# Odd mixer: reduction and scaling of the S5 input `u` on the vector engine, with new staging buffers in the arena

A Trainium2 kernel in raw Bass, reviewed for correctness before it was run.

## The reference

~~~python
import math
import jax, jax.numpy as jnp
from jax import lax
import numpy as np
D_MODEL = 2048
BATCH = 1
SEQ = 256
DEPTH = 2
N_EVEN = (DEPTH + 1) // 2
N_ODD = DEPTH // 2
HEAD_DIM = 128
FOX_HEADS = (D_MODEL // 2) // HEAD_DIM
RET_HEADS = (D_MODEL // 2) // HEAD_DIM
FOX_WIDTH = FOX_HEADS * HEAD_DIM
RET_WIDTH = RET_HEADS * HEAD_DIM
Q_BLOCK = 128
RET_CHUNK = 128
S5_WIDTH = D_MODEL // 2
S5_GROUP = 16
S5_GROUPS = S5_WIDTH // S5_GROUP
S5_STATE = 64
CONV_WIDTH = D_MODEL // 2
CONV_K = 3
MEM_LEN = 256
XA_HEADS = 4
XA_HEAD_DIM = 128
XA_WIDTH = XA_HEADS * XA_HEAD_DIM
D_FF = 4 * D_MODEL
EVEN_IN = 3 * FOX_WIDTH + FOX_HEADS + 4 * RET_WIDTH
ODD_IN = S5_WIDTH + 3 * CONV_WIDTH
MIX_OUT = FOX_WIDTH + RET_WIDTH
EPS = 1e-6
ROPE_BASE = 10000.0
kernel_name = 'hybrid_fox_retnet_s5_shortconv_trunk'
F32 = jnp.float32
def rmsnorm(x, g):
    xf = x.astype(F32)
    y = xf * lax.rsqrt(jnp.mean(xf * xf, axis=-1, keepdims=True) + EPS)
    return (y * g.astype(F32)).astype(x.dtype)
def to_heads(t, n_heads):
    b, l, _ = t.shape
    return t.reshape(b, l, n_heads, -1).transpose(0, 2, 1, 3)
def fox_attention(q, k, v, f_logit):
    b, h, l, d = q.shape
    nq = l // Q_BLOCK
    c = jnp.cumsum(jax.nn.log_sigmoid(f_logit.astype(F32)), axis=1).transpose(0, 2, 1)
    qb = q.reshape(b, h, nq, Q_BLOCK, d).transpose(2, 0, 1, 3, 4)
    cb = c.reshape(b, h, nq, Q_BLOCK).transpose(2, 0, 1, 3)
    kpos = jnp.arange(l)
    scale = d ** -0.5
    def block(args):
        qi, ci, i = args
        s = jnp.einsum('bhqd,bhkd->bhqk', qi, k, preferred_element_type=F32) * scale
        s = s + ci[..., None] - c[:, :, None, :]
        qpos = i * Q_BLOCK + jnp.arange(Q_BLOCK)
        s = jnp.where(qpos[:, None] >= kpos[None, :], s, -jnp.inf)
        p = jax.nn.softmax(s, axis=-1)
        return jnp.einsum('bhqk,bhkd->bhqd', p.astype(v.dtype), v)
    o = lax.map(block, (qb, cb, jnp.arange(nq)))
    return o.transpose(1, 0, 3, 2, 4).reshape(b, l, h * d)
def rotary(t):
    d = t.shape[-1]
    l = t.shape[2]
    half = d // 2
    inv = ROPE_BASE ** (-jnp.arange(half, dtype=F32) / half)
    ang = jnp.arange(l, dtype=F32)[:, None] * inv[None, :]
    cos, sin = jnp.cos(ang), jnp.sin(ang)
    t1 = t[..., :half].astype(F32)
    t2 = t[..., half:].astype(F32)
    return jnp.concatenate([t1 * cos - t2 * sin, t1 * sin + t2 * cos], axis=-1).astype(t.dtype)
def retention(q, k, v):
    b, h, l, d = q.shape
    cs = RET_CHUNK
    n = l // cs
    q = rotary(q)
    k = rotary(k) * (d ** -0.5)
    log_g = jnp.log1p(-jnp.exp2(-5.0 - jnp.arange(h, dtype=F32)))
    pos = jnp.arange(cs, dtype=F32)
    diff = pos[:, None] - pos[None, :]
    dmask = jnp.where(diff >= 0, jnp.exp(log_g[:, None, None] * jnp.maximum(diff, 0.0)), 0.0)
    zeta = jnp.exp(log_g[:, None] * (cs - 1 - pos)[None, :])
    xi = jnp.exp(log_g[:, None] * (pos + 1)[None, :])
    g_chunk = jnp.exp(log_g * cs)
    qc = q.reshape(b, h, n, cs, d)
    kc = k.reshape(b, h, n, cs, d)
    vc = v.reshape(b, h, n, cs, d)
    s = jnp.einsum('bhnid,bhnjd->bhnij', qc, kc, preferred_element_type=F32) * dmask[None, :, None]
    o_intra = jnp.einsum('bhnij,bhnje->bhnie', s, vc.astype(F32))
    kv = jnp.einsum('bhnjd,hj,bhnje->nbhde', kc.astype(F32), zeta, vc.astype(F32))
    def step(r, kv_n):
        return g_chunk[None, :, None, None] * r + kv_n, r
    _, r_prev = lax.scan(step, jnp.zeros_like(kv[0]), kv)
    o_cross = jnp.einsum('bhnid,nbhde->bhnie', qc.astype(F32), r_prev) * xi[None, :, None, :, None]
    o = (o_intra + o_cross).reshape(b, h, l, d)
    mu = jnp.mean(o, axis=-1, keepdims=True)
    var = jnp.mean(jnp.square(o - mu), axis=-1, keepdims=True)
    o = (o - mu) * lax.rsqrt(var + EPS)
    return o.transpose(0, 2, 1, 3).reshape(b, l, h * d)
def s5_mixer(u, a_re, a_im, b_re, b_im, c_re, c_im, d_skip, log_step, w_glu):
    bsz, l, _ = u.shape
    uf = u.astype(F32).reshape(bsz, l, S5_GROUPS, S5_GROUP)
    lam = lax.complex(jnp.minimum(a_re.astype(F32), -1e-4), a_im.astype(F32))
    step = jnp.exp(log_step.astype(F32))
    a_bar = jnp.exp(lam * step)
    b_bar = ((a_bar - 1.0) / lam)[..., None] * lax.complex(b_re.astype(F32), b_im.astype(F32))
    bu = jnp.einsum('blgc,gpc->blgp', uf.astype(jnp.complex64), b_bar)
    a_seq = jnp.broadcast_to(a_bar, (l,) + a_bar.shape)
    def combine(e1, e2):
        a1, b1 = e1
        a2, b2 = e2
        return a1 * a2, a2 * b1 + b2
    states = jax.vmap(lambda bu_b: lax.associative_scan(combine, (a_seq, bu_b), axis=0)[1])(bu)
    c_mat = lax.complex(c_re.astype(F32), c_im.astype(F32))
    y = jnp.einsum('blgp,gcp->blgc', states, c_mat).real + d_skip.astype(F32) * uf
    y = y.reshape(bsz, l, S5_WIDTH)
    g = jax.nn.gelu(y)
    return (g * jax.nn.sigmoid(g @ w_glu.astype(F32))).astype(u.dtype)
def short_conv_mixer(h, gate_b, gate_c, conv_w):
    z = gate_c * h
    rhs = conv_w[:, None, :].astype(z.dtype)
    y = lax.conv_general_dilated(z, rhs, window_strides=(1,), padding=[(CONV_K - 1, 0)],
                                 dimension_numbers=('NWC', 'WIO', 'NWC'),
                                 feature_group_count=z.shape[-1])
    return gate_b * y
def even_mixer(xn, w_in, b_forget, w_out):
    proj = xn @ w_in
    cuts = [FOX_WIDTH, 2 * FOX_WIDTH, 3 * FOX_WIDTH, 3 * FOX_WIDTH + FOX_HEADS,
            3 * FOX_WIDTH + FOX_HEADS + RET_WIDTH, 3 * FOX_WIDTH + FOX_HEADS + 2 * RET_WIDTH,
            3 * FOX_WIDTH + FOX_HEADS + 3 * RET_WIDTH]
    fq, fk, fv, ff, rq, rk, rv, rg = jnp.split(proj, cuts, axis=-1)
    fox = fox_attention(to_heads(fq, FOX_HEADS), to_heads(fk, FOX_HEADS), to_heads(fv, FOX_HEADS), ff + b_forget)
    ret = retention(to_heads(rq, RET_HEADS), to_heads(rk, RET_HEADS), to_heads(rv, RET_HEADS))
    ret = (jax.nn.silu(rg.astype(F32)) * ret).astype(xn.dtype)
    return jnp.concatenate([fox.astype(xn.dtype), ret], axis=-1) @ w_out
def odd_mixer(xn, w_in, a_re, a_im, b_re, b_im, c_re, c_im, d_skip, log_step, w_glu, conv_w, w_out):
    proj = xn @ w_in
    cuts = [S5_WIDTH, S5_WIDTH + CONV_WIDTH, S5_WIDTH + 2 * CONV_WIDTH]
    u, h, gb, gc = jnp.split(proj, cuts, axis=-1)
    ssm = s5_mixer(u, a_re, a_im, b_re, b_im, c_re, c_im, d_skip, log_step, w_glu)
    conv = short_conv_mixer(h, gb, gc, conv_w).astype(xn.dtype)
    return jnp.concatenate([ssm, conv], axis=-1) @ w_out
def cross_attention(xn, memn, wq, wkv, wo):
    b, l, _ = xn.shape
    m = memn.shape[1]
    q = (xn @ wq).reshape(b, l, XA_HEADS, XA_HEAD_DIM)
    k, v = jnp.split(memn @ wkv, 2, axis=-1)
    k = k.reshape(b, m, XA_HEADS, XA_HEAD_DIM)
    v = v.reshape(b, m, XA_HEADS, XA_HEAD_DIM)
    s = jnp.einsum('blhd,bmhd->bhlm', q, k, preferred_element_type=F32) * (XA_HEAD_DIM ** -0.5)
    p = jax.nn.softmax(s, axis=-1)
    o = jnp.einsum('bhlm,bmhd->blhd', p.astype(v.dtype), v).reshape(b, l, XA_WIDTH)
    return o @ wo
def sq_relu_mlp(xn, w1, w2):
    return jnp.square(jax.nn.relu(xn @ w1)) @ w2
def setup_inputs(seed: int = 0) -> dict:
    key = jax.random.key(seed)
    ks = jax.random.split(key, 32)
    def nrm(k, shape, scale):
        return jax.random.normal(k, shape, F32) * scale
    def gain(k, shape):
        return 1.0 + 0.05 * jax.random.normal(k, shape, F32)
    n_idx = jnp.arange(S5_STATE, dtype=F32)
    a_im0 = jnp.broadcast_to(math.pi * n_idx, (N_ODD, S5_GROUPS, S5_STATE))
    return {
        'x': nrm(ks[0], (BATCH, SEQ, D_MODEL), 1.0),
        'mem': nrm(ks[1], (BATCH, MEM_LEN, D_MODEL), 1.0),
        'norm_mix': gain(ks[2], (DEPTH, D_MODEL)),
        'norm_xattn': gain(ks[3], (DEPTH, D_MODEL)),
        'norm_mlp': gain(ks[4], (DEPTH, D_MODEL)),
        'norm_mem': gain(ks[5], (D_MODEL,)),
        'norm_final': gain(ks[6], (D_MODEL,)),
        'ab_w_in': nrm(ks[7], (N_EVEN, D_MODEL, EVEN_IN), D_MODEL ** -0.5),
        'ab_b_forget': 3.0 + 0.1 * jax.random.normal(ks[8], (N_EVEN, FOX_HEADS), F32),
        'ab_w_out': nrm(ks[9], (N_EVEN, MIX_OUT, D_MODEL), MIX_OUT ** -0.5),
        'cd_w_in': nrm(ks[10], (N_ODD, D_MODEL, ODD_IN), D_MODEL ** -0.5),
        's5_a_re': -0.5 + 0.01 * jax.random.normal(ks[11], (N_ODD, S5_GROUPS, S5_STATE), F32),
        's5_a_im': a_im0 + 0.01 * jax.random.normal(ks[12], (N_ODD, S5_GROUPS, S5_STATE), F32),
        's5_b_re': nrm(ks[13], (N_ODD, S5_GROUPS, S5_STATE, S5_GROUP), (2 * S5_GROUP) ** -0.5),
        's5_b_im': nrm(ks[14], (N_ODD, S5_GROUPS, S5_STATE, S5_GROUP), (2 * S5_GROUP) ** -0.5),
        's5_c_re': nrm(ks[15], (N_ODD, S5_GROUPS, S5_GROUP, S5_STATE), (2 * S5_STATE) ** -0.5),
        's5_c_im': nrm(ks[16], (N_ODD, S5_GROUPS, S5_GROUP, S5_STATE), (2 * S5_STATE) ** -0.5),
        's5_d': nrm(ks[17], (N_ODD, S5_GROUPS, S5_GROUP), 1.0),
        's5_log_step': jax.random.uniform(ks[18], (N_ODD, S5_GROUPS, S5_STATE), F32,
                                          minval=math.log(1e-3), maxval=math.log(1e-1)),
        's5_w_glu': nrm(ks[19], (N_ODD, S5_WIDTH, S5_WIDTH), S5_WIDTH ** -0.5),
        'conv_w': nrm(ks[20], (N_ODD, CONV_K, CONV_WIDTH), CONV_K ** -0.5),
        'cd_w_out': nrm(ks[21], (N_ODD, MIX_OUT, D_MODEL), MIX_OUT ** -0.5),
        'xa_wq': nrm(ks[22], (DEPTH, D_MODEL, XA_WIDTH), D_MODEL ** -0.5),
        'xa_wkv': nrm(ks[23], (DEPTH, D_MODEL, 2 * XA_WIDTH), D_MODEL ** -0.5),
        'xa_wo': nrm(ks[24], (DEPTH, XA_WIDTH, D_MODEL), XA_WIDTH ** -0.5),
        'mlp_w1': nrm(ks[25], (DEPTH, D_MODEL, D_FF), D_MODEL ** -0.5),
        'mlp_w2': nrm(ks[26], (DEPTH, D_FF, D_MODEL), D_FF ** -0.5),
    }
def reference(x, mem, norm_mix, norm_xattn, norm_mlp, norm_mem, norm_final,
              ab_w_in, ab_b_forget, ab_w_out, cd_w_in,
              s5_a_re, s5_a_im, s5_b_re, s5_b_im, s5_c_re, s5_c_im, s5_d, s5_log_step, s5_w_glu,
              conv_w, cd_w_out, xa_wq, xa_wkv, xa_wo, mlp_w1, mlp_w2):
    memn = rmsnorm(mem, norm_mem)
    h = x
    for layer in range(DEPTH):
        xn = rmsnorm(h, norm_mix[layer])
        if layer % 2 == 0:
            e = layer // 2
            mix = even_mixer(xn, ab_w_in[e], ab_b_forget[e], ab_w_out[e])
        else:
            o = layer // 2
            mix = odd_mixer(xn, cd_w_in[o], s5_a_re[o], s5_a_im[o], s5_b_re[o], s5_b_im[o],
                            s5_c_re[o], s5_c_im[o], s5_d[o], s5_log_step[o], s5_w_glu[o],
                            conv_w[o], cd_w_out[o])
        h = h + mix.astype(h.dtype)
        xa = cross_attention(rmsnorm(h, norm_xattn[layer]), memn, xa_wq[layer], xa_wkv[layer], xa_wo[layer])
        h = h + xa.astype(h.dtype)
        ff = sq_relu_mlp(rmsnorm(h, norm_mlp[layer]), mlp_w1[layer], mlp_w2[layer])
        h = h + ff.astype(h.dtype)
    return rmsnorm(h, norm_final)
_drawn_inputs = setup_inputs
def setup_inputs(seed=0):
    import zlib
    import numpy as np
    out = dict(_drawn_inputs(seed))
    spreads = {}
    factors = {'norm_xattn': 8.0,
     'norm_mem': 5.629,
     'ab_b_forget': 23.907,
     's5_a_re': 64.0,
     's5_a_im': 47.704,
     's5_b_re': 64.0,
     's5_b_im': 64.0,
     's5_c_re': 64.0,
     's5_c_im': 64.0,
     's5_log_step': 56.36}
    for name, (base, spread) in spreads.items():
        noise = np.random.default_rng([zlib.crc32(name.encode()), seed]).standard_normal(out[name].shape)
        drawn = base * np.exp(spread * noise) if base else spread * noise
        out[name] = __import__('jax').numpy.asarray(drawn.astype(out[name].dtype))
    for name, factor in factors.items():
        out[name] = (out[name] * factor).astype(out[name].dtype)
    return out
~~~

## The kernel before

This version passed the check below.

Parts that the change does not touch are left out, as marked.

~~~python
from contextlib import ExitStack
import concourse.bass as bass
import numpy as np
from concourse import mybir
F32 = mybir.dt.float32
F32R = mybir.dt.float32r
BF16 = mybir.dt.bfloat16
I32 = mybir.dt.int32
ACT = mybir.ActivationFunctionType
ALU = mybir.AluOpType
AX = mybir.AxisListType
P = 128
D = 2048
L = 256
TOK = L // P
NB = 512
BLOCKS = D // NB
FF = 4 * D
EPS = 1e-6
HD = 128
HALVES = 8
RING = 4
CHUNK = 1024
CHUNKS = FF // CHUNK
G, GC, ST = 64, 16, 64
Q = G // 2
T8 = 8
J = L // T8
GW = T8 * GC
NEG = -1.0e30
MIX, XAT, MLP, MEM = 0, 32, 64, 96
# ... lines 32 to 62 left out
Q_ORDER = [(0, 0), (1, 0), (2, 0), (0, 1), (1, 1), (2, 1), (3, 0), (3, 1)]
Q_DONE = [Q_ORDER.index((hh, 1)) + 1 for hh in range(4)]
UNIT_BLOCKS = {"full": 1, "wide": 1, "pair": 2, "seq": 2, "mixed": 4, "heads": 2, "query": 2}
STEP_RATES = {"half": 32, "unit": 4, "block": 8, "hid": 4}
def trunk(nc, x, mem, norm_mix, norm_xattn, norm_mlp, norm_mem, norm_final, ab_w_in, ab_b_forget,
# ... lines 68 to 71 left out
    with ctx:
        def sb(name, shape, dt=F32):
            return ctx.enter_context(nc.sbuf_tensor(name, shape, dt))
        def sem(name):
            return ctx.enter_context(nc.semaphore(name))
# ... lines 77 to 95 left out
        kvk = sb("kvk", [P, 4, L])
        kvv = sb("kvv", [P, TOK, NB])
        A_SIZE = 11200
        arena = sb("arena", [P, A_SIZE])
        def view(at, n, pattern=None, p=P, **sizes):
            assert at + n <= A_SIZE
            a = arena[0:p, at:at + n]
            return a.rearrange(pattern, **sizes) if pattern else a
        memt = view(0, 4096, "p (t n) -> p t n", t=TOK)
        grow = view(4096, 128)
        crow = view(4224, 128)
        mrow = view(4352, 128)
        s5row = view(4352, 128)
        s5b = view(4480, 1024, "p (r q c) -> p r q c", r=2, q=Q)
        s5c = view(5504, 1024, "p (r q c) -> p r q c", r=2, q=Q)
        pw = view(6528, 576, "p (r k q) -> p r k q", r=2, k=9)
        pb = view(7104, 512, "p (r k q) -> p r k q", r=2, k=8)
        par = view(2048, 16 * 32, "p (k q) -> p k q", k=16)
        craw = view(1024, 1024, "p (r t k) -> p r t k", r=2, t=4)
        ptmp = view(2560, 512, "p (k q) -> p k q", k=16)
        etab = view(1024, 1024, "p (b q r w) -> p b q r w", b=2, q=2, r=2)
        vtmp = view(2048, 288)
        gtmp = view(2336, 288)
        vtmp2 = view(2624, 288)
        gtmp2 = view(4192, 288)
        vtmp3 = view(2912, 288)
        ksb = view(3200, 240, p=2 * 2 * GC)
        same = view(3440, GC, p=2 * 2 * GC)
        vlast, glast = (view(at_, 64, "p (a q c) -> p a q c", a=2, q=2) for at_ in (3456, 3520))
        skip = view(3680, 256, "p (k c) -> p k c", p=2 * 2 * GC, k=16)
        fac = view(8192, 2048, "p (b f q r w) -> p b f q r w", b=2, f=2, q=2, r=2)
        fput = [view(8192 + 512 * v, 512) for v in range(3)]
        cz = [view(at_, 576, "p (q r w) -> p q r w", q=2, r=2) for at_ in (7616, 10240)]
        eb = view(10816, 256, "p (b q r w) -> p b q r w", b=2, q=2, r=2)
        nat = view(0, 1024, "p (t n) -> p t n", t=TOK)
        hid = view(0, 1024, "p (b n) -> p b n", b=4)
        rot = view(1024, 1024, "p (t n) -> p t n", t=TOK)
        rtmp = view(2048, 1024, "p (a t h n) -> p a t h n", a=2, t=TOK, h=4)
        qT = view(3072, 1024, "p (h n) -> p h n", h=4)
        kT = view(4096, 1024, "p (h n) -> p h n", h=4)
        vn = view(5120, 1024, "p (t n) -> p t n", t=TOK)
        gate = view(6144, 1024, "p (t n) -> p t n", t=TOK)
        ro = view(7168, 1024, "p (t n) -> p t n", t=TOK)
        pr = view(8192, 1024, "p (b n) -> p b n", b=2)
        pT = view(9216, 1024, "p (b n) -> p b n", b=2)
        dec = view(10240, 768, "p (h n) -> p h n", h=2)
        fbias = [view(at_, 4 * 384, "p (h n) -> p h n", h=4) for at_ in (1024, 6144)]
        stat = sb("stat", [P, 8, 6])
        mv = sb("mv", [P, 8, 2])
        kst_nat = view(10176, 1024, "p (t n) -> p t n", t=TOK)
        kst = view(10176, 1024)
        trit = sb("trit", [P, L])
        lgt = sb("lgt", [P, 4, TOK, 8])
        idle = view(8192, L)
        wff = view(0, 2048, "p (k n) -> p k n", k=16)
        wf2 = yt[0][:, 0, :].rearrange("p (k n) -> p k n", n=16)
        zT16 = sb("zT16", [16, L])
        twin = sb("twin", [16, 8])
        YB, Y_FIRST = 4, 12
        CB = J // T8
        SCAN_STEPS = T8 - 1 + 2 * (CB - 1)
        UT0 = view(0, 2112, "p (r q j) -> p r q j", r=2, q=Q)
        UT = UT0[:, :, :, 1:J + 1]
        S = view(2112, 2048, "p (r j q) -> p r j q", r=2, q=Q)
        row4 = view(4160, L)
        srow = view(4416, L, "p (i j) -> p i j", i=T8)
        usum = [view(4672 + L * v, L) for v in range(2)]
        uT = view(9408, 1024, "p (b i j) -> p b i j", b=4, i=T8)
        Yc = view(4160, 1024, "p (b i n) -> p b i n", p=2 * J, b=YB, i=T8)
        ETb = [view(5184, 1024, "p (q r w) -> p q r w", q=4, r=2),
               kvv[:, :, :].rearrange("p t n -> p (t n)").rearrange("p (q r w) -> p q r w", q=4, r=2)]
        ETb.append(view(8384, 1024, "p (q r w) -> p q r w", q=4, r=2))
        Tc = [t.rearrange("p (s q w) -> p s q w", s=2, q=2) for t in (
            view(5184, 512), view(5696, 512), kvk[:, 0:2].rearrange("p h n -> p (h n)"),
            kvk[:, 2:4].rearrange("p h n -> p (h n)"))]
        CAb = [yt[n][:, 4 * b:4 * b + 4, :].rearrange("p k n -> p (k n)").bitcast(F32)
               .rearrange("p (q r s w) -> p q r s w", q=2, r=2, s=2) for n in range(2) for b in range(2)]
        rc = [view(at_, 512) for at_ in (4160, 4672)]
        a8x = view(10432, 512, "p (r k q) -> p r k q", r=2, k=T8)
        hn = view(6336, 1024, "p (t n) -> p t n", t=TOK)
        zT = view(7360, 1024, "p (k n) -> p k n", k=4)
        cv = view(8384, 1024, "p (k n) -> p k n", k=4)
        a8 = sb("a8", [P, 2, T8, Q])
        onat = view(9408, 1024, "p (t n) -> p t n", t=TOK)
        yy = view(6336, 2048, "p (t n) -> p t n", t=TOK)
        sg = view(4096, 2048, "p (t n) -> p t n", t=TOK)
        gfin = view(6144, 2048)
        fin = view(2048, 4096, "p (t n) -> p t n", t=TOK)
        acc = ctx.enter_context(nc.psum_tensor("acc", [P, 4, NB], F32))
        tp = ctx.enter_context(nc.psum_tensor("tp", [P, 2, NB], F32))
        at = ctx.enter_context(nc.psum_tensor("at", [P, 2, NB], F32))
        fb_d = nc.dram_tensor("fb_d", [GC, Q, 2, P], F32, kind="Internal").ap()
        fp_d = nc.dram_tensor("fp_d", [T8, Q, 2, P], F32, kind="Internal").ap()
        et_d = nc.dram_tensor("et_d", [P, Q, 2, GW], F32, kind="Internal").ap()
        ca_d = nc.dram_tensor("ca_d", [P, Q, 2, 144], F32, kind="Internal").ap()
        k_d = nc.dram_tensor("k_d", [GC, G, 240], F32, kind="Internal").ap()
        u_d = nc.dram_tensor("u_d", [2, Q * GC, L], F32, kind="Internal").ap()
        r_d = nc.dram_tensor("r_d", [1, L], F32, kind="Internal").ap()
        kv_d = nc.dram_tensor("kv_d", [2, P, 1024], F32, kind="Internal").ap()
        t_d = nc.dram_tensor("t_d", [P, G, GW], F32, kind="Internal").ap()
        c_d = nc.dram_tensor("c_d", [8, L], F32, kind="Internal").ap()
        y_d = nc.dram_tensor("y_d", [2, L, Q * GC], F32, kind="Internal").ap()
        raw_first, mem_first, idle_set = sem("raw_first"), sem("mem_first"), sem("idle_set")
        tail_done, tail_add, tail_sq = sem("tail_done"), sem("tail_add"), sem("tail_sq")
        raw_landed = [sem(f"raw_landed{s}") for s in range(RING)]
        hi_ready = sem("hi_ready")
        lo_ready = sem("lo_ready")
        half_used = sem("half_used")
        acc_free = [sem(f"acc_free{p}") for p in range(2)]
        tp_full = sem("tp_full")
        tp_free = [sem(f"tp_free{b}") for b in range(2)]
        at_full = sem("at_full")
        at_free = [sem(f"at_free{b}") for b in range(2)]
        hi_put = sem("hi_put")
        hid_relu, hid_sq, hid_ready = (sem(n) for n in ("hid_relu", "hid_sq", "hid_ready"))
        wide_done = sem("wide_done")
        ssq_ready = sem("ssq_ready")
        var_ready, sd_ready, rstd_ready = sem("var_ready"), sem("sd_ready"), sem("rstd_ready")
        rot_ready = sem("rot_ready")
        hi_in, kv_out, kv_in = sem("hi_in"), sem("kv_out"), sem("kv_in")
        act_step, dve_step, pool_step = sem("act_step"), sem("dve_step"), sem("pool_step")
        cst = {n: sem(f"ld_{n}") for n in ("id", "cst", "grow", "mrow", "mem", "x", "s5", "ff", "tri", "skip", "gf")}
        dec_in = [sem(f"dec_in{b}") for b in range(2)]
        q_ready = sem("q_ready")
        rstd8 = sem("rstd8")
        mem_in = [sem(f"mem_in{b}") for b in range(BLOCKS)]
        x_in = [sem(f"x_in{b}") for b in range(BLOCKS)]
        gain_ready = sem("gain_ready")
        sm_max, sm_p = sem("sm_max"), sem("sm_p")
        ro_stat, ro_ready = sem("ro_stat"), sem("ro_ready")
        ff_hi, ff_split, ff_z, ff_log, ff_act = (sem(n) for n in ("ff_hi", "ff_split", "ff_z", "ff_log", "ff_act"))
        c_ready = sem("c_ready")
        c_out, c_in, fb_ready = sem("c_out"), [sem(f"c_in{g}") for g in range(2)], sem("fb_ready")
        sm_exp = sem("sm_exp")
# ... lines 230 to 239 left out
        ksb_zero = sem("ksb_zero")
        u_out = sem("u_out")
        r_out, r_in, r_ready, u_ready = (sem(n) for n in ("r_out", "r_in", "r_ready", "u_ready"))
        u_in, et_in = [sem(f"u_in{s}") for s in range(2)], [sem(f"et_in{b}") for b in range(3)]
        ca_in = [sem(f"ca_in{b}") for b in range(4)]
# ... lines 245 to 256 left out
        E_UNITS = [("rq", 0), ("rk", 0), ("rv", 0), ("rg", 0), ("rq", 1), ("rk", 1), ("rv", 1),
                   ("rg", 1), ("fq", 0), ("fk", 0), ("fv", 0), ("fq", 1), ("fk", 1), ("fv", 1)]
        FW = 1024
        E_COL = {"fq": 0, "fk": FW, "fv": 2 * FW, "rq": 3 * FW + 8, "rk": 4 * FW + 8,
                 "rv": 5 * FW + 8, "rg": 6 * FW + 8}
        O_UNITS = [("u", 0), ("u", 1), ("h", 0), ("gc", 0), ("gb", 0), ("h", 1), ("gc", 1), ("gb", 1)]
        O_KIND = ["wide", "heads"] + 6 * ["full"]
        O_COL = {"u": 0, "h": 1024, "gb": 2048, "gc": 3072}
        OUT_ORDER = (2, 3, 0, 1)
        TAB_CHUNKS = (3, 4, 5, 6)
        FACTOR_T, STORE_T = (0, 2, 4), 16
        DVE_T = [32 + 6 * k - 2 for k in range(16)]
        CHUNK_T = [32 + 6 * k + 1 for k in range(16)]
        ROWS_T, SIN_T = 8, 29
        X8_T, SCAN_T, Y_T = 25, 39, 53
        SCALE = float(HD) ** -0.5
# ... lines 273 to 280 left out
        OB = 4 + 14 + 4 + 2 + 4 + 8 * CHUNKS - 1
# ... lines 282 to 297 left out
        def last_parts(q0):
            return ([s5b[:, r, q0:q0 + 2, :] for r in range(2)],
                    [pb[:, r, T8 - 1, q0:q0 + 2].unsqueeze(2).to_broadcast([P, 2, GC]) for r in range(2)])
        def half_weights(t, kind, i):
            if kind in ("heads", "query"):
# ... lines 303 to 310 left out
        def _(sp):
# ... lines 312 to 359 left out
            def factor_loads(s):
# ... lines 361 to 371 left out
                if (s - 28) % 6 == 0 and 0 <= k < 16:
# ... lines 373 to 377 left out
                    for f, v in enumerate((fb_d, fp_d)):
                        rows = v[:, 2 * k:2 * k + 2].rearrange("m q r w -> m (q r w)").unsqueeze(0 if f else 1)
                        sp.dma_start(fac[:, k % 2, f].rearrange("p q r w -> p (q r w)"),
                                     rows.to_broadcast([GC, T8, 512])).then_inc(f_in[k % 2], 16)
            def mlp(layer, apart=()):
                def step(c, first=False, t0=None):
# ... lines 384 to 436 left out
            def s5_loads(s):
# ... lines 438 to 445 left out
                for k in (s - Y_T - 4, s - Y_T - 3):
                    if 0 <= k < 16:
                        b = k % 4
                        if k == 0:
                            sp.wait_ge(t_out, 16 * T8)
                            for c in range(2):
                                sp.wait_ge(ca_out[c], 16 * 8)
# ... lines 453 to 1049 left out
        def _(act):
# ... lines 1051 to 1424 left out
            def s5_slots(t):
# ... lines 1426 to 1432 left out
                if 0 <= k < 16:
# ... lines 1434 to 1436 left out
                    at_copy(lambda bank: [
                        (Yc[:, b, :, q * GC:(q + 1) * GC], bank[2 * J * q:2 * J * (q + 1), 0:GW]
                         .rearrange("p (i c) -> p i c", i=T8)) for q in range(2)])
                    n = p.n["at"] - 1
                    act.wait_ge(at_free[n % 2], n // 2 + 1)
                    act.dma_start(y_d.rearrange("s (j i) n -> (s j) i n", i=T8)[
                        :, :, 2 * GC * k:2 * GC * (k + 1)], Yc[:, b]).then_inc(y_out[b], 16)
            def odd_slots(o, i):
# ... lines 1445 to 1449 left out
                if prev and i == (2 if prev[0] == "gb" else 3):
                    if prev[0] == "h":
                        scaled(hn, 4)
                    elif prev[0] == "gb":
                        if prev[1] == 0:
                            act.wait_ge(u_out, 32)
                        scaled(onat, 4)
                if prev and prev[0] == "gc" and i == 5:
# ... lines 1458 to 1539 left out
        def _(dve):
# ... lines 1541 to 1588 left out
            def mean_square(m):
                dve.wait_ge(ssq_ready, 4 * (m + 1))
                link(dve.tensor_reduce(nrm[:, 2, 0:2], ssq[:, :, :], AX.X, ALU.add))
                dve.tensor_scalar(nrm[:, 0, 0:2], nrm[:, 2, 0:2], 1.0 / D, EPS, ALU.mult, ALU.add)\
                   .then_inc(var_ready, 1)
            def inverse_root(dst, w, count, at_=0):
                dve.wait_ge(sd_ready, count)
                ms, sd, r, e = (nrm[:, k, at_:at_ + w] for k in range(4))
                link(dve.reciprocal(r, sd))
                link(dve.tensor_tensor(e, r, r, ALU.mult))
# ... lines 1599 to 1679 left out
            def softmax_max(causal, scale=None, row=None, ahead=0):
# ... lines 1681 to 1692 left out
                else:
                    for t in range(TOK):
                        c = slice(t * L, (t + 1) * L)
                        last = dve.tensor_reduce(smx[:, m % 2, 2, t:t + 1], at[:, n % 2, c], AX.X, ALU.max)
                    link(last)
                if row is None:
# ... lines 1699 to 1751 left out
            def even_slots(e, i):
# ... lines 1753 to 1760 left out
                if e == 1 and i == 1:
                    n = p.n["at"]
                    dve.wait_ge(at_full, n + 1)
                    dve.tensor_reduce(zT16[:, :], at[0:16, n % 2, :].rearrange("p (a n) -> p n a", a=2), AX.X,
                                      ALU.add).then_inc(at_free[n % 2], 1)
                if e == 0 and i == 1:
# ... lines 1767 to 1869 left out
            def mlp(layer, m, next_row, final, params=None, tables=None):
                n_wide = p.n["at"]
                p.bump("at", 2)
                def hidden_sum(hh, wide=False):
                    if wide and hh < 2:
                        n = n_wide + hh
                        dve.wait_ge(at_full, n + 1)
                        dve.tensor_reduce(hid[:, hh, :], at[:, n % 2, :].rearrange("p (a n) -> p n a", a=2), AX.X,
                                          ALU.add).then_inc(at_free[n % 2], 1)
                        return
# ... lines 1880 to 1884 left out
                    bank = acc[:, 2 * par_ + hh % 2, :]
                    ins = dve.tensor_reduce(hid[:, hh, :], bank.rearrange("p (a n) -> p n a", a=2), AX.X, ALU.add)
                    if hh % 2:
                        ins.then_inc(acc_free[par_], 1)
# ... lines 1889 to 1936 left out
                step(True, False, params)
                with dve.Fori(0, trips) as r:
                    p.enter(r, dict(STEP_RATES))
                    step(False, False)
                    p.leave(trips)
                for k in range(len(apart)):
                    step(False, False, tables, 32 * k)
                step(False, True)
            def xq_first(i):
                if i == 2:
                    add_block(3, 1, 0)
                if i == 3:
                    lo_parts(xt, 12, XAT)
                if i == 5:
                    mean_square(2)
                if i == 6:
                    rms(2, root_count(2))
            attention_and_out(0, xq_first, 2, MLP)
            mlp(0, 3, MIX + 16, False, s5_params, re_tables)
            p.bump("at", 3 + 16 + 2)
            def convolve(g):
                n = p.n["tp"]
                for b in range(2):
                    dve.wait_ge(tp_free[(n + b) % 2], (n + b) // 2 + 1)
                for s in range(3):
                    for k in range(4):
                        w = gain[:, 112 + (2 - s) * 8 + 4 * g + k:112 + (2 - s) * 8 + 4 * g + k + 1]
                        if s == 0:
                            last = dve.tensor_scalar(cv[:, k, :], zT[:, k, :], w, None, ALU.mult)
                        else:
                            last = dve.scalar_tensor_tensor(
                                out=cv[:, k, s:], in0=zT[:, k, 0:L - s], scalar=w, in1=cv[:, k, s:],
                                op0=ALU.mult, op1=ALU.add)
                    link(last)
                p.bump("tp", 2)
            S5 = S.rearrange("p r (c i) q -> p r c i q", i=T8)
            def advance(now, before, re, im, shape):
                t1, t2 = (v[:, 0:2 * shape[0] * Q].rearrange("p (r n q) -> p r n q", r=2, q=Q) for v in rc)
                dve.tensor_tensor(t1, before, re, ALU.mult)
                for r in range(2):
                    last = dve.tensor_tensor(t2[:, r], before[:, 1 - r], im[:, r], ALU.mult)
                link(last)
                link(dve.tensor_tensor(t1, t1, t2, ALU.add))
                return dve.tensor_tensor(now, now, t1, ALU.add)
            def scan(m):
                if m == 0:
                    dve.tensor_scalar(a8x[:, 0], a8[:, 1], -1.0, None, ALU.mult)
                    link(dve.tensor_copy(a8x[:, 1], a8[:, 1]))
                    for n in (at_before_x + 6, at_before_x + 7):
                        dve.wait_ge(at_free[n % 2], n // 2 + 1)
                if m < T8 - 1:
                    i = m + 1
                    wide = [P, 2, CB, Q]
                    last = advance(S5[:, :, :, i, :], S5[:, :, :, i - 1, :],
                                   a8[:, 0, 0, :].unsqueeze(1).unsqueeze(1).to_broadcast(wide),
                                   a8x[:, :, 0, :].unsqueeze(2).to_broadcast(wide), (CB,))
                else:
                    c = (m - T8 + 1) // 2 + 1
                    r = slice(0, T8 // 2) if (m - T8 + 1) % 2 == 0 else slice(T8 // 2, T8)
                    wide = [P, 2, T8 // 2, Q]
                    last = advance(S5[:, :, c, r], S5[:, :, c - 1, T8 - 1, :].unsqueeze(2).to_broadcast(wide),
                                   a8[:, 0, r].unsqueeze(1).to_broadcast(wide), a8x[:, :, r], (T8 // 2,))
                if m == SCAN_STEPS - 1:
                    last.then_inc(scan_ready, 1)
                else:
                    link(last)
            def u_block(g, hh):
                both = usum[hh % 2]
                back = 1 if g == 0 else 2 - hh // 2
                par_ = parity(p, back)
                if g == 0 and hh < 2:
                    n = at_before_u + hh
                    dve.wait_ge(at_full, n + 1)
                    bank = at[:, n % 2, :]
                else:
                    dve.wait_ge(*((wide_done, 2) if g == 0 and hh == 2 else
                                  (half_used, p.at("half", hh - 3 if g else 0))))
                    bank = acc[:, 2 * par_ + hh % 2, :]
                total = dve.tensor_reduce(both, bank.rearrange("p (a n) -> p n a", a=2), AX.X, ALU.add)
                if g == 0 and hh < 2:
                    total.then_inc(at_free[n % 2], 1)
                    dve.wait_ge(at_free[n % 2], n // 2 + 1)
                elif hh % 2:
                    total.then_inc(acc_free[par_], 1)
                    wait_freed(dve, p, back)
                else:
                    link(total)
                if hh == 0:
                    dve.wait_ge(*((u_out, 16) if g else (r_ready, 1)))
                dve.tensor_tensor(uT[:, hh], both.rearrange("p (j i) -> p i j", i=T8), srow, ALU.mult)\
                   .then_inc(u_ready, 1)
            def odd_slots(o, i):
                t = 8 * o + i
                if o == 0:
                    pair_slots(i, MIX + 16, 13)
                    if i == 6:
                        mean_square(4)
                    if i == 7:
                        rms(4, root_count(4))
                if o == 1 and i == 1:
                    for hh in range(4):
                        u_block(0, hh)
                if o == 2 and i < 4:
                    u_block(1, i)
                prev = O_UNITS[o - 1] if 1 <= o <= 8 else None
                if prev and prev[0] == "gc" and i == 3:
                    dve.wait_ge(half_used, p.at("half"))
                    wait_freed(dve, p, 2)
                    par_ = parity(p, 1)
                    for tt in range(TOK):
                        last = dve.scalar_tensor_tensor(
                            out=hn[:, tt, :], in0=acc[:, 2 * par_ + tt, :], scalar=rstd[:, 4, tt:tt + 1],
                            in1=hn[:, tt, :], op0=ALU.mult, op1=ALU.mult)
                    last.then_inc(acc_free[par_], 1)
                if prev and prev[0] == "gc" and i == 6:
                    convolve(prev[1])
                if prev and prev[0] == "gb" and i == 4:
                    n = p.n["tp"]
                    for b in range(2):
                        dve.wait_ge(tp_full, n + b + 1)
                        dve.tensor_tensor(cv[:, 2 * b:2 * b + 2, :], tp[:, (n + b) % 2, :].rearrange(
                            "p (k n) -> p k n", k=2), cv[:, 2 * b:2 * b + 2, :], ALU.mult).then_inc(gb_prod, 1)
                if prev and prev[0] == "gb" and i == 5:
                    lo_parts(yt, 8 + 4 * prev[1], src=cv)
                if 0 <= t - SCAN_T < SCAN_STEPS:
                    scan(t - SCAN_T)
            for o in range(8):
                unit(O_KIND[o], lambda i, o=o: odd_slots(o, i))
            def conv_adds(i, n):
                if i in (0, 3):
                    add_block(n + i // 2, 2 - i // 2, 0 if i else -2)
            unit("pair", lambda i: odd_slots(8, i))
            def conv_out_slots(i):
                odd_slots(9, i)
                conv_adds(i, 0)
                if i == 7:
                    lo_parts(xt, 0)
            unit("pair", conv_out_slots)
            def open_gate(b, block):
                c = slice(b * NB, (b + 1) * NB)
                dve.wait_ge(acc_free[block % 2], block // 2 + 1)
                dve.tensor_tensor(sg[:, :, c], sg[:, :, c], yy[:, :, c], ALU.mult).then_inc(ssm_ready, 1)
            def glu_slots(i):
                conv_adds(i, 2)
                if i == 0:
                    lo_parts(xt, 4)
                if i == 6:
                    open_gate(0, p.n["block"])
            unit("seq", glu_slots)
            def gate_slots(i):
                if i == 1:
                    lo_parts(yt, 0)
                if i == 2:
                    open_gate(1, p.n["block"] - 1)
                if i == 4:
                    lo_parts(yt, 4)
            unit("pair", gate_slots)
            def last_slots(i):
                if i == 1:
                    add_block(0, 2, -2)
                if i == 3:
                    add_block(1, 1, 0)
                if i in (4, 6):
                    lo_parts(xt, 0 if i == 4 else 4, XAT + 16)
            unit("pair", last_slots)
            def xq1_first(i):
                if i in (1, 2):
                    add_block(1 + i, 3 - i, -2 if i == 1 else 0)
                if i in (2, 3):
                    lo_parts(xt, 8 + 4 * (i - 2), XAT + 16)
# ... lines 2107 to 2114 left out
            for t in range(TOK):
# ... lines 2116 to 2122 left out
                dve.wait_ge(tail_sq, 2 * t + 2)
                link(dve.tensor_reduce(nrm[:, 2, t:t + 1], ssq[:, t, :], AX.X, ALU.add))
                dve.tensor_scalar(nrm[:, 0, t:t + 1], nrm[:, 2, t:t + 1], 1.0 / D, EPS, ALU.mult, ALU.add)\
                   .then_inc(var_ready, 1)
# ... lines 2127 to 2131 left out
        def _(pool):
# ... lines 2133 to 2228 left out
            T = {n: par[:, i, :] for n, i in par_of.items()}
            X = [ptmp[:, i, :] for i in range(16)]
# ... lines 2231 to 2296 left out
                tt(o[:, 0], X[4], X[5], ALU.subtract)
                tt(o[:, 1], X[6], X[7], ALU.add)
            for k in range(6, -1, -1):
                times(pb[:, :, k, :], pb[:, :, k + 1, :], a_re, a_im)
            link(pool.memset(pw[:, 0, 0, :], 1.0))
            link(pool.memset(pw[:, 1, 0, :], 0.0))
            for k in range(1, 9):
                times(pw[:, :, k, :], pw[:, :, k - 1, :], a_re, a_im)
            for r in range(2):
                link(pool.tensor_copy(a8[:, r, 0, :], pw[:, r, 8, :]))
            for k in range(1, T8):
                times(a8[:, :, k, :], a8[:, :, k - 1, :], a8[:, 0, 0, :], a8[:, 1, 0, :])
            pool.tensor_scalar(pw[:, 1, :, :], pw[:, 1, :, :], -1.0, None, ALU.mult).then_inc(prep_done, 1)
            pool.wait_ge(prep_done, 1)
            for k in range(16):
                b, q0 = k % 2, 2 * k
                if k == 0:
                    link(pool.memset(ksb[:, 0:112], 0.0))
                    eye4 = [ident[0:4 * GC, GC * v:GC * (v + 1)] for v in range(4)]
                    tt(same, eye4[0], eye4[1], ALU.add)
                    tt(same, same, eye4[2], ALU.add)
                    tt(same, same, eye4[3], ALU.add)
                    pool.wait_ge(cst["skip"], 64)
                    tt(skip, skip, same.unsqueeze(1).to_broadcast([4 * GC, 16, GC]), ALU.mult)
                    pool.memset(gtmp[:, 0:1], 0.0).then_inc(ksb_zero, 1)
                    pool.wait_ge(ksb_zero, 1)
                if k >= 2:
                    pool.wait_ge(at_full, at_before_tab + k - 1)
                    pool.wait_ge(ca_out[b], 16 * (k // 2))
                    pool.wait_ge(et_out[b], 16 * (k // 2))
                pool.wait_ge(f_in[b], 32 * (k // 2 + 1))
                e, tv = etab[:, b, :, 1, :], gtmp[:, 0:2 * P].rearrange("p (q w) -> p q w", q=2)
                (br, bi), (pbr, pbi) = ((fac[:, b, f, :, r, :] for r in range(2)) for f in range(2))
                tt(e, br, pbi, ALU.mult)
                tt(tv, bi, pbr, ALU.mult)
                tt(e, e, tv, ALU.add)
                (br, bi), (pbr, pbi) = last_parts(q0)
                tt(glast[:, 0], br, pbi, ALU.mult)
                tt(glast[:, 1], bi, pbr, ALU.mult)
                cr, ci, pr_, pi_ = table_parts(s5c, pw, q0, 9)
                t1 = gtmp2.rearrange("p (q i c) -> p q i c", q=2, i=9)
                t2 = gtmp.rearrange("p (q i c) -> p q i c", q=2, i=9)
                tt(t1, cr, pi_, ALU.mult)
                tt(t2, ci, pr_, ALU.mult)
                for s in range(2):
                    ln = slice(64 * s, 64 * s + 64)
                    tt(eb[ln, b, :, 1, s * GC:(s + 1) * GC], glast[ln, 0], glast[ln, 1], ALU.add)
                last = pool.tensor_tensor(cz[b][:, :, 1, :].rearrange("p q (i c) -> p q i c", i=9), t1, t2,
                                          ALU.subtract)
                last.then_inc(s5_im, 1)
                pool.wait_ge(s5_im, k + 1)
            pool.wait_ge(k_out, 32 * 16)
            for i in range(T8):
                pool.dma_start(t_d.rearrange("(c i) g w -> i c g w", i=T8)[i], k_d[:, :, 112 - GC * i:240 - GC * i]).then_inc(t_out, 16)
            pool.wait_ge(rstd_ready, 5)
            pool.dma_start(r_d[0].rearrange("(p t) -> p t", t=TOK), rstd[:, 4, :]).then_inc(r_out, 16)
            pool.wait_ge(r_out, 16)
            pool.dma_start(row4, r_d.to_broadcast([P, L])).then_inc(r_in, 16)
            pool.wait_ge(r_in, 16)
            spread = row4.rearrange("p (j i t) -> p t i j", i=T8, t=TOK)
            link(pool.tensor_copy(srow[:, :, 0:J // 2], spread[:, 0]))
            pool.tensor_copy(srow[:, :, J // 2:J], spread[:, 1]).then_inc(r_ready, 1)
            for g in range(2):
                pool.wait_ge(u_ready, 4 * (g + 1))
                if g == 0:
                    pool.memset(UT0[:, :, :, 0:1], 0.0).then_inc(ut_zero, 1)
                pool.dma_start(u_d[g].rearrange("(b p) n -> p b n", b=4), uT.rearrange("p b i j -> p b (i j)"))\
                    .then_inc(u_out, 16)
                pool.wait_ge(u_out, 16 * (g + 1))
                pool.dma_start(UT[:, g], u_d[g].rearrange("(q c) (i j) -> (c i) q j", q=Q, i=T8)).then_inc(u_in[g], 16)
            for n in range(2):
                pool.memset(yt[n][:, 0:8, :].bitcast(F32), 0.0).then_inc(ca_zero, 1)
            pool.wait_ge(gb_prod, 4)
            for k0, k1 in ((0, Y_FIRST), (Y_FIRST, 16)):
                for b in range(YB):
                    pool.wait_ge(y_out[b], 16 * (k1 // YB))
                for s in range(2):
                    c0, c1 = 2 * GC * k0, 2 * GC * k1
                    pool.dma_start(yy[:, :, s * NB + c0:s * NB + c1],
                                   y_d[s].rearrange("(t p) n -> p t n", p=P)[:, :, c0:c1]).then_inc(y_in[s], 16)
            wait_block(OB + 9 + 4 + 2 + 4 + 2 + 4)
            pool.dma_start(gfin, norm_final.rearrange("(a n) -> a n", a=1).to_broadcast([P, D]))\
                .then_inc(cst["gf"], 16)
            pool.wait_ge(cst["gf"], 16)
            for b in range(2):
                wait_block(OB + 9 + 4 + 2 + 4 + 2 + 4 + 8 * CHUNKS - 1 - 4 + b)
                c = slice(b * NB, (b + 1) * NB)
                pool.tensor_tensor(fin[:, :, c], h[:, :, c], gfin[:, c].unsqueeze(1).to_broadcast([P, TOK, NB]),
                                   ALU.mult).then_inc(hg_ready, 1)
                pool.wait_ge(hg_ready, b + 1)
_INS = ["x", "mem", "norm_mix", "norm_xattn", "norm_mlp", "norm_mem", "norm_final", "ab_w_in", "ab_b_forget",
        "ab_w_out", "cd_w_in", "s5_a_re", "s5_a_im", "s5_b_re", "s5_b_im", "s5_c_re", "s5_c_im", "s5_d",
        "s5_log_step", "s5_w_glu", "conv_w", "cd_w_out", "xa_wq", "xa_wkv", "xa_wo", "mlp_w1", "mlp_w2"]
def _shape_constants():
    f = np.float32
    half = HD // 2
    inv = (f(10000.0) ** (-np.arange(half, dtype=f) / f(half))).astype(f)
    ang = np.arange(L, dtype=f)[:, None] * inv[None, :]
    by_token = lambda v: v.astype(f).reshape(TOK, P, half).transpose(1, 0, 2).reshape(P, -1)
    rope = np.concatenate([by_token(np.cos(ang)), by_token(np.sin(ang))], axis=1)
    log_g = np.log1p(-np.exp2(-5.0 - np.arange(8, dtype=np.float64)))
    diff = np.arange(L)[None, :] - np.arange(P)[:, None]
    d = np.where(diff >= 0, np.exp(log_g[:, None, None] * np.maximum(diff, 0)), 0.0) * HD ** -0.5
    decay = np.concatenate([d, d[:, :, 0:P]], axis=2).transpose(1, 0, 2).astype(f)
    tri = (np.arange(L)[None, :] >= np.arange(P)[:, None]).astype(f)
    causal = np.where(np.arange(P)[None, :] <= np.arange(P)[:, None], 0.0, NEG).astype(f)
    return {"rope": rope, "decay": decay, "tri": tri, "causal": causal, "eye": np.eye(P, dtype=f)}
def kernel(**inputs):
    import concourse.bacc as bacc
    from concourse.bass_utils import run_bass_kernel_spmd
    nc = bacc.Bacc("TRN2", target_bir_lowering=False, num_devices=1)
    arrays, args = {}, []
    given = {n: np.ascontiguousarray(inputs[n]) for n in _INS}
    given.update({n: np.ascontiguousarray(a) for n, a in _shape_constants().items()})
    for name, a in given.items():
        arrays[f"in_{name}"] = a
        args.append(nc.dram_tensor(f"in_{name}", a.shape, mybir.dt.from_np(a.dtype), kind="ExternalInput").ap())
    args.append(nc.dram_tensor("out_0", (1, L, D), F32, kind="ExternalOutput").ap())
    trunk(nc, *args)
    r = run_bass_kernel_spmd(nc, [arrays], core_ids=[0])
    return r.results[0]["out_0"]
~~~

## The change

The change splits `u_block` into `u_sum`, which adds the two halves of a PSUM bank, and `u_scale`, which applies the per-token norm row. The two accumulator banks of the first `u` half are emptied before the two `at` banks, so the accumulator goes back to TensorE without waiting for `r_ready`. Four `usum` buffers hold the unscaled sums in the meantime. A second `uT` buffer lets the second half be scaled without waiting for the first half's DMA out.

~~~diff
--- before.py
+++ after.py
@@ -158,10 +158,10 @@
         UT = UT0[:, :, :, 1:J + 1]
         S = view(2112, 2048, "p (r j q) -> p r j q", r=2, q=Q)
         row4 = view(4160, L)
         srow = view(4416, L, "p (i j) -> p i j", i=T8)
-        usum = [view(4672 + L * v, L) for v in range(2)]
-        uT = view(9408, 1024, "p (b i j) -> p b i j", b=4, i=T8)
+        usum = [view(at_, L) for at_ in (4672, 4928, 6336, 6592)]
+        uT = [view(at_, 1024, "p (b i j) -> p b i j", b=4, i=T8) for at_ in (9408, 7360)]
         Yc = view(4160, 1024, "p (b i n) -> p b i n", p=2 * J, b=YB, i=T8)
         ETb = [view(5184, 1024, "p (q r w) -> p q r w", q=4, r=2),
                kvv[:, :, :].rearrange("p t n -> p (t n)").rearrange("p (q r w) -> p q r w", q=4, r=2)]
         ETb.append(view(8384, 1024, "p (q r w) -> p q r w", q=4, r=2))
@@ -1999,10 +1999,9 @@
                 if m == SCAN_STEPS - 1:
                     last.then_inc(scan_ready, 1)
                 else:
                     link(last)
-            def u_block(g, hh):
-                both = usum[hh % 2]
+            def u_sum(g, hh):
                 back = 1 if g == 0 else 2 - hh // 2
                 par_ = parity(p, back)
                 if g == 0 and hh < 2:
                     n = at_before_u + hh
@@ -2011,20 +2010,21 @@
                 else:
                     dve.wait_ge(*((wide_done, 2) if g == 0 and hh == 2 else
                                   (half_used, p.at("half", hh - 3 if g else 0))))
                     bank = acc[:, 2 * par_ + hh % 2, :]
-                total = dve.tensor_reduce(both, bank.rearrange("p (a n) -> p n a", a=2), AX.X, ALU.add)
+                total = dve.tensor_reduce(usum[hh], bank.rearrange("p (a n) -> p n a", a=2), AX.X, ALU.add)
                 if g == 0 and hh < 2:
                     total.then_inc(at_free[n % 2], 1)
                     dve.wait_ge(at_free[n % 2], n // 2 + 1)
                 elif hh % 2:
                     total.then_inc(acc_free[par_], 1)
                     wait_freed(dve, p, back)
                 else:
                     link(total)
-                if hh == 0:
-                    dve.wait_ge(*((u_out, 16) if g else (r_ready, 1)))
-                dve.tensor_tensor(uT[:, hh], both.rearrange("p (j i) -> p i j", i=T8), srow, ALU.mult)\
+            def u_scale(g, hh):
+                if g == 0 and hh == 0:
+                    dve.wait_ge(r_ready, 1)
+                dve.tensor_tensor(uT[g][:, hh], usum[hh].rearrange("p (j i) -> p i j", i=T8), srow, ALU.mult)\
                    .then_inc(u_ready, 1)
             def odd_slots(o, i):
                 t = 8 * o + i
                 if o == 0:
@@ -2033,12 +2033,18 @@
                         mean_square(4)
                     if i == 7:
                         rms(4, root_count(4))
                 if o == 1 and i == 1:
+                    for hh in (2, 3):
+                        u_sum(0, hh)
+                if o == 1 and i == 5:
+                    for hh in (0, 1):
+                        u_sum(0, hh)
                     for hh in range(4):
-                        u_block(0, hh)
+                        u_scale(0, hh)
                 if o == 2 and i < 4:
-                    u_block(1, i)
+                    u_sum(1, i)
+                    u_scale(1, i)
                 prev = O_UNITS[o - 1] if 1 <= o <= 8 else None
                 if prev and prev[0] == "gc" and i == 3:
                     dve.wait_ge(half_used, p.at("half"))
                     wait_freed(dve, p, 2)
@@ -2359,9 +2365,9 @@
             for g in range(2):
                 pool.wait_ge(u_ready, 4 * (g + 1))
                 if g == 0:
                     pool.memset(UT0[:, :, :, 0:1], 0.0).then_inc(ut_zero, 1)
-                pool.dma_start(u_d[g].rearrange("(b p) n -> p b n", b=4), uT.rearrange("p b i j -> p b (i j)"))\
+                pool.dma_start(u_d[g].rearrange("(b p) n -> p b n", b=4), uT[g].rearrange("p b i j -> p b (i j)"))\
                     .then_inc(u_out, 16)
                 pool.wait_ge(u_out, 16 * (g + 1))
                 pool.dma_start(UT[:, g], u_d[g].rearrange("(q c) (i j) -> (c i) q j", q=Q, i=T8)).then_inc(u_in[g], 16)
             for n in range(2):
~~~

## The check

The check is the build for the chip, then a run in the instruction-level simulator with its race detector on. The run must end, and the outputs must be finite and agree with the reference within bounds. The ways it can end:

A. it passes
B. a data race: two accesses to the same memory (SBUF, PSUM or DRAM) that nothing orders, a PSUM bank conflict among them
C. a semaphore race: a wait that different increments can meet, or an increment or clear that is not ordered with a wait and can change what the wait sees
D. deadlock or hang: instructions wait on each other for ever, whether the build finds the cycle, the simulator stops, or the run times out
E. NaN or inf turns up in an output or on the way
F. wrong values: finite, but they differ from the reference by more than the check allows
G. a read of memory that was never written or still holds another tile's data, or an access out of bounds
H. the build refuses the kernel: no space, an operand or instruction that the hardware rules do not allow, or a check of the builder such as low-precision accumulation
I. the chip stops the program with an error

## The review, before the run

**Arena placement (most risk).** The new ranges are `usum[2]` 6336–6592, `usum[3]` 6592–6848 and `uT[1]` 7360–8384. They miss every other buffer in use by the `u` path: `UT0` 0–2112, `S` 2112–4160, `row4`/`srow` 4160–4672, `usum[0:2]` 4672–5184, `ETb[0]` 5184–6208, `ETb[2]` 8384–9408 and `uT[0]` 9408–10432. They do alias `s5c`, `pw`, `pb`, `cz[0]`, the head of `fac`, `hn` and `zT`.

**`usum[2:4]` over `s5c`/`pw`.** These are now written at o=1, i=1, before any wait on `r_ready`. The pool's last reads of `s5c` and `pw` come before its 16th `s5_im` increment. TensorE needs that table half for table product 15, and it issues the `u` unit later in order. The `wide_done` ≥ 2 wait therefore covers the pool; DVE's own reads are earlier in its program and are waited for there through `link`. The old `usum` lay over `s5b` and was also written before `r_ready`.

**`uT[1]` over `cz[0]`, `pb`, `fac`.** It is written from t=16, after DVE has passed `dve.wait_ge(r_ready, 1)` at t=13, so the pool loop is finished. The open point is the last store of `cz[0]` to `ca_d` (k=14), because the visible pool waits reach only `16 * (k // 2)`. The old `uT[:, 3]` covered 10176–10432 and already overlapped `cz[1]` (10240–10816), which feeds the later k=15 store. It passed with the same `r_ready` gate. The same ordering should cover k=14, but the lines are omitted, so this place deserves the least trust.

**`uT[1]` against `zT` (same addresses).** ACT handles `zT` at o=4, i=5 (t=37), while its explicit `act.wait_ge(u_out, 32)` comes only at o=5. A chain closes the gap:
- The pool waits `u_out` ≥ 32 before it issues the `UT[:, 1]` load on `u_in[1]`.
- is followed on TensorE: the state products starting at t=27 (`X8_T + 2`) use both `UT` halves, so TensorE waits on `u_in[1]`.
- The later transposes that give `zT` come after that on TensorE, and ACT waits for them.

**`usum[2:4]` against `hn`.** ACT writes `hn` at o=3, i=3 (t=27). DVE's last reads are at t=18 and t=19. ACT needs the `h` unit's last half (t=23), which needs DVE's low-part split for that half. DVE issues that split after t=19.

**Dropped `u_out` wait in DVE.** Each `uT` buffer is now written once, so no write-after-read against the first DMA remains. `onat` covers only `uT[0]` and still waits for 32.

**Same-engine hazards.** The Trainium skill, "VectorE: DVE Perf Modes", says the drain does not make a read-after-write on one engine safe.
- `u_sum(0, 2)` is linked.
- `u_sum(0, 3)` uses `acc_free` and `wait_freed`.
- `u_sum(0, 0)` and `u_sum(0, 1)` wait on `at_free` at `n // 2 + 1`.
- In g=1, even `hh` links and odd `hh` uses `wait_freed`.

Every sum is thus complete before its scale. `usum[hh]` is rewritten at t=16–19 after reads at t=13; the old two-buffer form reused a slot sooner.

**Counts.** `u_ready` still gets 4 + 4 against waits of 4 and 8. DVE can now run into the second four before the pool has taken the first, which is harmless for ≥ waits on one in-order producer. `u_out` reaches 32. The `at_free` and `acc_free` totals are unchanged: one increment per `at` bank, one per block.

**PSUM and deadlock.** `acc` for the wide block is still released at i=1, on the same `p` state as before. The `at` banks move from t=9 to t=13, and the next `at` users are the state products at t=27. No shown DVE slot between i=1 and i=5 waits on those banks. `r_ready` depends on `k_out` and `rstd_ready` ≥ 5 (`rms(4)` at o=0, i=7), both earlier, so there is no cycle.

**Shapes and numerics.** `uT[g][:, hh]` and `usum[hh]` keep their old shapes, and the pool indexes `uT[g]`. Each element gets the same sum and product. All 256 columns are written before being read.

Chances: A 88%, B 6%, C 1%, D 2%, E 0.5%, F 1%, G 0.5%, H 0.5%, I 0.5%.

Forecast: A

## The result

The version failed with a data race.

~~~text
RaceCondition: Single-core race (core 0)
WRITE(arena) without proper synchronization with prior op READ(arena) which is DVE instruction #1113, but this WRITE is only synchronized with DVE instructions through #1112.
Prior Instruction I-17104 : DVE TensorTensor wait:S[r_ready]>=1 out=[dt.float32@arena_set+9408:[[11200, 128], [1, 256]]] in=[dt.float32@arena_set+4672:[[11200, 128], [1, 8], [8, 32]], dt.float32@arena_set+4416:[[11200, 128], [1, 256]]] op=AluOpType.mult  update:S[u_ready]++1
Current Instruction I-17115 : DVE TensorReduce wait:S[half_used]>=461 out=[dt.float32@arena_set+4672:[[11200, 128], [1, 256]]] in=[dt.float32@acc_set:[[2048, 128], [1, 256], [256, 2]]] op=AluOpType.add axis=AxisListType.X  update:S[dve_step]++1
~~~

## The repair

A later version passed the same check. Against the failing version:

~~~diff
--- before.py
+++ after.py
@@ -2005,18 +2005,20 @@
                 par_ = parity(p, back)
                 if g == 0 and hh < 2:
                     n = at_before_u + hh
                     dve.wait_ge(at_full, n + 1)
                     bank = at[:, n % 2, :]
                 else:
                     dve.wait_ge(*((wide_done, 2) if g == 0 and hh == 2 else
                                   (half_used, p.at("half", hh - 3 if g else 0))))
                     bank = acc[:, 2 * par_ + hh % 2, :]
+                if g and hh == 0:
+                    dve.wait_ge(u_ready, 4)
                 total = dve.tensor_reduce(usum[hh], bank.rearrange("p (a n) -> p n a", a=2), AX.X, ALU.add)
                 if g == 0 and hh < 2:
                     total.then_inc(at_free[n % 2], 1)
                     dve.wait_ge(at_free[n % 2], n // 2 + 1)
                 elif hh % 2:
                     total.then_inc(acc_free[par_], 1)
                     wait_freed(dve, p, back)
                 else:
                     link(total)
~~~

## Why

**The two instructions.** The prior one waits on `r_ready`, reads arena offsets 4672 and 4416, writes 9408 and increments `u_ready`. Offset 4672 is `usum[0]`, 4416 is `srow` and 9408 is the start of `uT[0]`. That is `u_scale(0, 0)` at o=1, i=5.

The current one waits on `half_used`, reduces an `acc` bank into offset 4672 and updates `dve_step`. Only a g=1 `u_sum` with hh=0 fits: it writes `usum[0]` from `acc` and takes the `else: link(total)` branch. That is `u_sum(1, 0)` at o=2, i=0. It overwrites `usum[0]`, which `u_scale(0, 0)` reads. This is a write-after-read with both instructions on the vector engine.

**Why nothing orders them.** The changed order of the DVE work is:
- `u_sum(0, 2)`, `u_sum(0, 3)`, `u_sum(0, 0)`, `u_sum(0, 1)`, each followed by a wait on its own completion.
- `u_scale(0, 0)` to `u_scale(0, 3)`, each ending in `.then_inc(u_ready, 1)`. The changed code contains no DVE wait on `u_ready`. The visible waiter is the pool: `pool.wait_ge(u_ready, 4 * (g + 1))`.
- `u_sum(1, 0)`, which before its write waits only on `half_used`.

The last DVE completion that DVE waits for in this code is that of `u_sum(0, 1)`, through `dve.wait_ge(at_free[n % 2], n // 2 + 1)`. The next DVE instruction in this code is `u_scale(0, 0)`. This fits the message: the read is #1113, and the write is synchronized only through #1112. Naming #1112 as `u_sum(0, 1)` is an inference from the order of the code.

**Why the earlier form was ordered.** `u_block` alternated sum and scale over two slots, so a waited-for sum always stood between a scale and the next write of its slot:
- `usum[0]`, read by block (0, 0), was rewritten by block (0, 2). Block (0, 1)'s sum lay between and was waited for through `at_free`.
- `usum[0]`, read by block (0, 2), was rewritten by (1, 0). Block (0, 3)'s sum lay between, followed by `wait_freed`.
- `usum[1]`, read by block (0, 3), was rewritten by (1, 1). Block (1, 0)'s linked sum lay between.

The detector counts DVE instructions as a prefix ("through #1112"), so waiting for a later sum also covered the earlier scale. Grouping the four scales last left, in the code shown, no waited-for sum between `u_scale(0, 0)` and `u_sum(1, 0)`.

Only `usum[0]` is exposed. `u_sum(1, 0)` is linked, and its completion follows all four g=0 scales, so the later g=1 writes of `usum[1]`, `usum[2]` and `usum[3]` are covered.

**The repair.** One pair of lines does it: `if g and hh == 0:` and `dve.wait_ge(u_ready, 4)`, placed before the reduction. In the code shown `u_ready` is raised only by the scales, once each. At that point exactly four have been issued, so the value 4 means all four g=0 scales have completed. This is a real ordering edge and not a silencing of the check. DVE waits there on its own earlier instructions, which are already past `r_ready`, so the wait adds no cycle.

**What has nothing to do with it.** The new arena offsets, the second `uT`, the moved `at` reductions and the pool's `uT[g]` index are kept by the repair, and that version passed. The dropped `u_out` wait is not the cause either, because in `u_block` it stood after the reduction. Moving such a wait ahead of the reduction should also order the pair, through the pool, but would hold DVE for a DMA (not run).

**Not settled.** Lines left out may put other DVE instructions between the scales and `u_sum(1, 0)`. The message shows only that none of them supplied the ordering.

## On a chip

Harm on a chip is unlikely but not measured. The Trainium skill, "VectorE: DVE Perf Modes", describes a drain between Vector instructions, adds that a next one that is not held starts earlier, and measures stale same-engine read-after-write only between consecutive ones, removed by one intervening DVE op; here three more scales stand between the read and the overwrite. That page does not measure a write-after-read between two instructions, so the absence of harm is an inference.

## The review in hindsight

The step that went wrong is "`usum[hh]` is rewritten at t=16–19 after reads at t=13; the old two-buffer form reused a slot sooner." It took distance in slots for ordering. The old form did reuse slots sooner, but with a waited-for sum between each scale and the next write of its slot; the review did not look for the counterpart in the new order.

The section "Same-engine hazards" named waits for one direction only. "Every sum is thus complete before its scale" is right, yet it concerns the read after the write. The write after the read needed its own edge.

The code showed the gap. `u_scale` ends in `.then_inc(u_ready, 1)`, and the visible waits on `u_ready` belong to the pool. After the last `at_free` wait in `u_sum(0, 1)` come four scales. Then `u_sum(1, 0)` writes `usum[0]` behind a `half_used` wait alone. Listing the DVE sequence with its waits would have shown that, in the code printed, neither `u_scale(0, 0)` nor a later DVE instruction is waited for before that write; an edge could have come only from the lines left out.

"Dropped `u_out` wait in DVE" was right: that wait stood after the reduction, so it had not ordered this write of `usum[0]`. The doubt about `cz[0]` and `ca_d`, named as least trusted, did not stop the repaired version, which keeps that placement.

## What to carry to other kernels

When a fused step is split and its halves are regrouped, list for each staging slot its readers and the next writer, and name the wait between them, even when both run on one engine. An interleaved order can supply that edge by accident, because waiting for a later Vector instruction covers the earlier ones; a later DMA's completion need not cover an earlier DMA. Extra buffers and more slots between two uses are not an ordering. A semaphore that only another engine waits on gives the issuing engine no edge by itself.
